# A change to a kernel

A Trainium2 kernel in Tile for eight cores. Each change is traced through the code before it is run; then its result is given, and at the end why.

## The inputs

From the reference program:

~~~python
D_MODEL = 2048
BATCH = 1
SEQ = 512
DEPTH = 2
N_REC = (DEPTH + 1) // 2
N_ATT = DEPTH // 2
RG_WIDTH = 2048
RG_HEADS = 8
RG_BLOCK = RG_WIDTH // RG_HEADS
CONV_WIDTH = 4
RG_C = 8.0
HG_HEADS = 16
HG_DK = 128
HG_DV = 128
HG_QK = HG_HEADS * HG_DK
HG_WIDTH = HG_HEADS * HG_DV
HG_CHUNK = 64
REC_IN = 2 * RG_WIDTH + 2 * HG_QK + 2 * HG_WIDTH
REC_OUT = RG_WIDTH + HG_WIDTH
REC_SPLITS = (RG_WIDTH, 2 * RG_WIDTH, 2 * RG_WIDTH + HG_QK,
              2 * RG_WIDTH + 2 * HG_QK, 2 * RG_WIDTH + 2 * HG_QK + HG_WIDTH)
ATT_HEADS = 8
ATT_DH = 128
ATT_QK = ATT_HEADS * 2 * ATT_DH
ATT_WIDTH = ATT_HEADS * 2 * ATT_DH
ATT_IN = 2 * ATT_QK + 2 * ATT_WIDTH
ATT_SPLITS = (ATT_QK, 2 * ATT_QK, 2 * ATT_QK + ATT_WIDTH)
ATT_BLOCK = 128
ROPE_DIM = ATT_DH // 4
ROPE_THETA = 500000.0
NORM_EPS = 1e-6
SUBLN_EPS = 1e-5
kernel_name = 'hybrid_rglru_hgrn2_diffattn'
_drawn_inputs = setup_float32
def setup_float32(seed: int = 0) -> dict:
    key = jax.random.key(0)
    ks = jax.random.split(key, 24)
    f32 = jnp.float32
    def nrm(k, shape, scale):
        return jax.random.normal(k, shape, f32) * scale
    u = jax.random.uniform(ks[10], (N_REC, RG_WIDTH), f32, 0.9, 0.999)
    a0 = u ** (1.0 / RG_C)
    rg_lambda = jnp.log(a0) - jnp.log1p(-a0)
    return {
        'x': nrm(ks[0], (BATCH, SEQ, D_MODEL), 1.0),
        'rec_norm': 1.0 + nrm(ks[1], (N_REC, D_MODEL), 0.01),
        'rec_w_in': nrm(ks[2], (N_REC, D_MODEL, REC_IN), D_MODEL ** -0.5),
        'rg_conv_w': nrm(ks[3], (N_REC, CONV_WIDTH, RG_WIDTH), CONV_WIDTH ** -0.5),
        'rg_conv_b': nrm(ks[4], (N_REC, RG_WIDTH), 0.01),
        'rg_w_gate_a': nrm(ks[5], (N_REC, RG_HEADS, RG_BLOCK, RG_BLOCK), RG_BLOCK ** -0.5),
        'rg_b_gate_a': nrm(ks[6], (N_REC, RG_WIDTH), 0.01),
        'rg_w_gate_x': nrm(ks[7], (N_REC, RG_HEADS, RG_BLOCK, RG_BLOCK), RG_BLOCK ** -0.5),
        'rg_b_gate_x': nrm(ks[8], (N_REC, RG_WIDTH), 0.01),
        'rg_lambda': rg_lambda,
        'hg_lb': nrm(ks[11], (N_REC, HG_QK), 0.5),
        'hg_out_norm': 1.0 + nrm(ks[12], (N_REC, HG_DV), 0.01),
        'rec_w_out': nrm(ks[13], (N_REC, REC_OUT, D_MODEL), REC_OUT ** -0.5),
        'att_norm': 1.0 + nrm(ks[14], (N_ATT, D_MODEL), 0.01),
        'att_w_in': nrm(ks[15], (N_ATT, D_MODEL, ATT_IN), D_MODEL ** -0.5),
        'att_q_norm': 1.0 + nrm(ks[16], (N_ATT, ATT_DH), 0.01),
        'att_k_norm': 1.0 + nrm(ks[17], (N_ATT, ATT_DH), 0.01),
        'att_lambda': nrm(ks[18], (N_ATT, 4, ATT_DH), 0.1),
        'att_sub_norm': 1.0 + nrm(ks[19], (N_ATT, 2 * ATT_DH), 0.01),
        'att_w_out': nrm(ks[20], (N_ATT, ATT_WIDTH, D_MODEL), ATT_WIDTH ** -0.5),
    }
def setup_float32(seed=0):
    import zlib
    import numpy as np
    out = dict(_drawn_inputs(seed))
    spreads = {}
    factors = {'rec_norm': 7.506,
     'rg_b_gate_a': 8.0,
     'rg_b_gate_x': 8.0,
     'hg_out_norm': 8.0,
     'att_norm': 8.0,
     'att_q_norm': 8.0,
     'att_k_norm': 8.0,
     'att_lambda': 2.699,
     'att_sub_norm': 8.0}
    for name, (base, spread) in spreads.items():
        noise = np.random.default_rng([zlib.crc32(name.encode()), seed]).standard_normal(out[name].shape)
        drawn = base * np.exp(spread * noise) if base else spread * noise
        out[name] = __import__('jax').numpy.asarray(drawn.astype(out[name].dtype))
    for name, factor in factors.items():
        out[name] = (out[name] * factor).astype(out[name].dtype)
    return out
def setup_inputs():
    return {k: jnp.asarray(v).astype(jnp.bfloat16) for k, v in setup_float32(0).items()}
~~~

## The kernel

This version passes the check below. Parts that the changes do not touch are left out, as marked.

~~~python
import math
import numpy as np
import concourse.bass as bass
from concourse.libnrt import PhysicalAddress, get_dma_mask_from_physical, logical_to_physical_core_id
from concourse import mybir
AF = mybir.ActivationFunctionType
OP = mybir.AluOpType
AX = mybir.AxisListType
BF = mybir.dt.bfloat16
F16 = mybir.dt.float16
F32 = mybir.dt.float32
U8 = mybir.dt.uint8
T = 512
D = 2048
GROUPS = [list(range(8))]
LAM_INIT = 0.8 - 0.6 * math.exp(-0.3)
HSCALE = 1.0 / 16.0
XSC = 64.0
def input_shard_spec():
    ax = ("core_a", "core_b", "hbm")
    return {
        "x": (None, ax, None),
# ... lines 23 to 33 left out
def _level_masks():
    s = np.arange(128)[:, None]
    ms = []
    h = 1
    while h <= 32:
        n = np.arange(64)[None, :] // h
        ms.append((s // (2 * h) == n) & ((s // h) % 2 == 0))
        h *= 2
    return np.concatenate(ms, 1).astype(np.uint8)
def _rope_tables():
    half = 16
    inv = 500000.0 ** (-np.arange(0, 32, 2, dtype=np.float64) / 32)
    ang = np.arange(T, dtype=np.float64)[:, None] * inv
    cos, sin = np.cos(ang), np.sin(ang)
    cc = np.concatenate([cos, cos], 1)
    ss = np.concatenate([-sin, sin], 1)
    tab = np.stack([cc, ss], 1)
    tab = tab.reshape(4, 128, 2, 32).transpose(1, 0, 2, 3)
    return np.ascontiguousarray(tab).astype(np.float32).reshape(128, 256)
def kernel(tc, ins, outs):
    import contextlib
    import ml_dtypes
    nc = tc.nc
    V, S, G, PE, SY = nc.vector, nc.scalar, nc.gpsimd, nc.tensor, nc.sync
    out = outs[0]
    x = ins["x"]
    ET = mybir.EngineType
    bf = ml_dtypes.bfloat16
    maskb = np.where(np.arange(128)[None, :] <= np.arange(128)[:, None], 0.0, -1e30).astype(np.float32)
    c_maskb = nc.inline_tensor(maskb.astype(bf), name="c_maskb")
    c_lvl = nc.inline_tensor(_level_masks(), name="c_lvl")
    c_rope = nc.inline_tensor(_rope_tables(), name="c_rope")
    with contextlib.ExitStack() as es:
        cst = es.enter_context(tc.tile_pool(name="cst", bufs=1))
        wp = es.enter_context(tc.tile_pool(name="wp", bufs=1))
        psA = es.enter_context(tc.tile_pool(name="psA", bufs=4, space=bass.MemoryType.PSUM))
        psB = es.enter_context(tc.tile_pool(name="psB", bufs=4, space=bass.MemoryType.PSUM))
        l0 = es.enter_context(contextlib.ExitStack())
        w0 = l0.enter_context(tc.tile_pool(name="w0", bufs=1))
        def mm_ps():
            return psA.tile([128, 512], F32, name="mm", tag="mm")
        def aux_ps(dt=F32, n=512):
            return psB.tile([128, n], dt, name="aux", tag="aux")
        wz = cst.tile([128, 512], BF, name="wz")
        V.memset(wz[:], 0.0)
        ident = cst.tile([128, 128], BF, name="ident")
        prow = cst.tile([16, 128], BF, name="prow")
        prow2 = cst.tile([128, 128], BF, name="prow2")
        lamrow = cst.tile([2, 128], BF, name="lamrow")
        xs = w0.tile([128, D], BF, name="xs", tag="s4", bufs=6)
# ... lines 84 to 87 left out
        ones_bf = cst.tile([128, 128], BF, name="ones_bf")
        V.memset(ones_bf[:], 1.0)
        V.memset(xs[64:128, :], 0.0)
        G.affine_select(out=ident[:], in_=ones_bf[:], pattern=[[-1, 128]], compare_op=OP.is_equal, fill=0.0, base=0, channel_multiplier=1)
# ... lines 92 to 94 left out
        def wload(name, gi, halves=1, w_t=None):
            if w_t is None:
                w_t = wp.tile([128, 16, 256], BF, name=f"w_{name}", tag="w8", bufs=6)
            v = w_in[0, :, bass.ds(pid * 256 + gi * 2048, 256)].rearrange("(k p) c -> p k c", p=128)
            n = 16 // halves
            for i in range(halves):
                SY.dma_start(out=w_t[:, i * n:(i + 1) * n, :], in_=v[:, i * n:(i + 1) * n, :])
            gw[name] = w_t
        w_f = wp.tile([128, 16, 256], BF, name="w_f", tag="w8", bufs=6)
        wf_v = w_in[0, :, bass.ds(pid * 256 + 3 * 2048, 256)].rearrange("(k p) c -> p k c", p=128)
        gw["f"] = w_f
        def wf_piece(i):
            SY.dma_start(out=w_f[:, 4 * i:4 * i + 4, :], in_=wf_v[:, 4 * i:4 * i + 4, :])
        S.dma_start(out=w_f[:, 0:4, :], in_=w_in[0, :, bass.ds(pida * 256 + 3 * 2048, 256)].rearrange("(k p) c -> p k c", p=128)[:, 0:4, :])
# ... lines 109 to 111 left out
        warmt = cst.tile([1, 1], F32, name="warmt")
        S.activation(warmt[:], ones_bf[0:1, 0:1], AF.Square)
        def vec_rows(r0, ap, n):
            SY.dma_start(out=prow2[r0:r0 + n, :], in_=ap)
        def load_rows():
            vec_rows(16, ins["rg_conv_w"][0, :, :].rearrange("t (m p) -> (t m) p", p=128), 8)
            vec_rows(24, ins["rg_conv_b"][0, :].rearrange("(m p) -> m p", p=128), 2)
            vec_rows(26, ins["rg_b_gate_a"][0, :].rearrange("(m p) -> m p", p=128), 2)
            vec_rows(28, ins["rg_b_gate_x"][0, :].rearrange("(m p) -> m p", p=128), 2)
            vec_rows(30, ins["hg_out_norm"][0:1, :], 1)
            vec_rows(31, ins["att_norm"][0, :].rearrange("(m p) -> m p", p=128), 2)
        NR = 33
        w_at = ins["att_w_in"]
        w_q = wp.tile([128, 16, 256], BF, name="w_q", tag="w8", bufs=6)
        wq_v = w_in[0, :, bass.ds(pid * 256 + 2 * 2048, 256)].rearrange("(k p) c -> p k c", p=128)
        identh = cst.tile([128, 128], F16, name="identh")
        V.tensor_copy(identh[:], ident[:])
        nhalf = cst.tile([128, 4], F32, name="nhalf")
        G.memset(nhalf[:], -0.5)
        def const_col(v, name):
            t_ = cst.tile([128, 1], F32, name=name)
            V.memset(t_[:], v)
            return t_
        splr = cst.tile([128, 128], BF, name="splr")
        V.memset(splr[:], 0.0)
        dg = cst.tile([128, 64], F16, name="dg")
# ... lines 138 to 143 left out
        def warm(n, w=512):
            for _ in range(n):
                wps = mm_ps()
                PE.matmul(wps[:, 0:w], lhsT=wz[:, 0:128], rhs=wz[:, 0:w], start=True, stop=True)
        class Coll:
            def __init__(self, dsts, extra=0, **kw):
                self.st = contextlib.ExitStack()
                self.cc = self.st.enter_context(tc.collective(replica_groups=GROUPS, shared_outs=list(dsts), sems=len(dsts) + extra, **kw))
                self.dsts = list(dsts)
                self.i = 0
            def send(self, src, pat="R p f -> S p R f", i=None, **kw):
                i = self.i if i is None else i
                d, s = self.dsts[i], self.cc.sems[i]
                if pat is None:
                    inc = self.cc.remote_dma_broadcast_einops(d, src, remote_sem=s, rearrange="R p (S f) -> S p R f")
                else:
                    inc = self.cc.remote_dma_broadcast_einops(d, src, remote_sem=s, repeat=pat, **kw)
                self.cc.wait_inc(s, inc, acquire=[d])
                self.i += 1
            def close(self):
                self.st.close()
        hTq = [wp.tile([128, 4096], F16, name=f"hT{i}", tag="h8", bufs=2) for i in range(2)]
        hTd = [w0.tile([128, 8, 512], F16, name=f"hTd{i}") for i in range(2)]
        xo = w0.tile([128, 8, 256], BF, name="xo", tag="s4", bufs=6)
        rsb = w0.tile([128, 8, 64], F16, name="rsb")
        XC = [(2 * c, 2 * c + 2) for c in range(8)]
        NXC = len(XC)
        def hTc(c):
            k0, k1 = XC[c]
            return hTq[k0 // 8][:, (k0 % 8) * 512:((k1 - 1) % 8 + 1) * 512].rearrange("p (r k t) -> p r k t", r=8, t=64)
        cx = Coll([hTc(c).rearrange("p r k t -> p r (k t)") for c in range(NXC)] + [rsb[:], xo[0:64, :, :]])
        def hT(k):
            for c, (k0, k1) in enumerate(XC):
                if k0 <= k < k1:
                    return hTc(c)[:, :, k - k0, :]
        warm(4)
        warm(2, 128)
        grec = cst.tile([128, 16], F32, name="grec")
        ss = cst.tile([64, 3], F32, name="ss")
        rstd = cst.tile([64, 1], F32, name="rstd")
        sq1 = w0.tile([64, 1024], BF, name="sq1", tag="mx", bufs=4)
        sq2 = w0.tile([64, 1024], BF, name="sq2", tag="mx", bufs=4)
        hs = w0.tile([128, 16, 64], F16, name="hs")
        tps = []
        def xT(c):
            k0, k1 = XC[c]
            tp = aux_ps(F32, 256)
            for k in range(k0, k1):
                PE.matmul(tp[:, (k - k0) * 64:(k - k0) * 64 + 64], lhsT=xs[:, k * 128:(k + 1) * 128], rhs=ident[:, 0:64], start=True, stop=True)
            tps.append(tp)
        def xsend(c):
            k0, k1 = XC[c]
            n = k1 - k0
            V.tensor_tensor(hs[:, k0:k1, :], tps[c][:, 0:n * 64].rearrange("p (q t) -> p q t", q=n), grec[:, k0:k1].unsqueeze(2).to_broadcast([128, n, 64]), OP.mult)
            cx.send(hs[:, k0:k1, :].rearrange("p k t -> p (k t)"))
        def wf_gate(i, k):
            S.activation(w_f[0:1, 4 * i, 0:1], hs[0:1, k, 0:1], AF.Copy)
            wf_piece(i)
        xT(0)
        xT(1)
        p_ps = aux_ps(BF, 128)
        PE.transpose(p_ps[:, 0:16], prow[0:16, :], ident[0:16, 0:16])
        V.tensor_scalar(grec[:], p_ps[:, 0:16], 1.0 / XSC, None, OP.mult)
        warm(2)
        xsend(0)
        xsend(1)
        for c in (2, 3):
            xT(c)
            xsend(c)
        wf_gate(2, 5)
        S.activation(sq1[:], xs[0:64, 0:1024], AF.Square, accum_out=ss[:, 0:1])
        S.activation(sq2[:, 0:576], xs[0:64, 1024:1600], AF.Square, accum_out=ss[:, 1:2])
        wf_gate(3, 7)
        S.activation(sq2[:, 576:1024], xs[0:64, 1600:2048], AF.Square, accum_out=ss[:, 2:3])
        warm(2)
        warm(1, 256)
        def f_chunk(c):
            k0, k1 = XC[c]
            for m in range(2):
                for k in range(k0, k1):
                    PE.matmul(f_ps[m][:].rearrange("p (r t) -> p r t", r=8), lhsT=gw["f"][:, k, m * 128:(m + 1) * 128], rhs=hT(k), start=(k == 0), stop=(k == 15))
        f_ps = [mm_ps() for _ in range(2)]
        f_chunk(0)
        for c in range(4, NXC):
            xT(c)
            xsend(c)
            if c == 5:
                ms = cst.tile([64, 1], F32, name="ms")
                V.reduce_sum(ms[:], ss[:], axis=AX.X)
                V.tensor_scalar(ms[:], ms[:], 1.0 / D, 1e-6, OP.mult, OP.add)
                G.tensor_tensor(rstd[:], ms[:], nhalf[0:64, 0:1], OP.pow)
        S.activation(w_q[0:1, 0, 0:1], hs[0:1, 15, 0:1], AF.Copy)
        SY.dma_start(out=w_q[:, 0:4, :], in_=wq_v[:, 0:4, :])
        S.activation(splr[0:2, :], lamrow[:], AF.Softplus, scale=-1.0)
        V.tensor_scalar(dg[0:64, :], ident[0:64, 0:64], rstd[:], XSC, OP.mult, OP.mult)
        rsl = cst.tile([128, 64], F16, name="rsl")
        def proj_cm(name, m, mid=None):
            ps = mm_ps()
            for k in range(16):
                if k == 8 and mid is not None:
                    mid()
                if name in ("f", "q"):
                    PE.matmul(ps[:].rearrange("p (r t) -> p r t", r=8), lhsT=gw[name][:, k, m * 128:(m + 1) * 128], rhs=hT(k), start=(k == 0), stop=(k == 15))
                else:
                    PE.matmul(ps[:], lhsT=gw[name][:, k, m * 128:(m + 1) * 128], rhs=hTd[k // 8][:, k % 8, :], start=(k == 0), stop=(k == 15))
            return ps
        def big(name, dt=F32):
            return w0.tile([128, 1024], dt, name=name, tag="s4", bufs=6)
        def half(m):
            return slice(m * 512, (m + 1) * 512)
        for c in range(1, NXC):
            f_chunk(c)
            if c == 4:
                rp = aux_ps(F32, 64)
                PE.matmul(rp[:, 0:64], lhsT=ones_bf[:], rhs=dg[:], start=True, stop=True)
                V.tensor_copy(rsl[:], rp[:, 0:64])
                cx.send(rsl[:])
                S.activation(w_q[0:1, 4, 0:1], rsl[0:1, 0:1], AF.Copy)
        Sall = w0.tile([128, 5248], F16, name="Sall")
        G.memset(xo[64:128, :, :], 0.0)
        G.memset(prow2[:], 0.0)
        for i in range(1, 4):
            SY.dma_start(out=w_q[:, 4 * i:4 * i + 4, :], in_=wq_v[:, 4 * i:4 * i + 4, :])
        gw["q"] = w_q
        lvlm = cst.tile([128, 6, 64], U8, name="lvlm")
# ... lines 269 to 271 left out
        wga = cst.tile([128, 2, 256], BF, name="wga")
        wgx = cst.tile([128, 2, 256], BF, name="wgx")
# ... lines 274 to 278 left out
        wo = wp.tile([128, 32, 256], BF, name="wo")
        SY.dma_start(out=wo[:, 0:16, :], in_=ins["rec_w_out"][0, 0:2048, :].rearrange("(k p) c -> p k c", p=128))
        SY.dma_start(out=wo[:, 16:32, :], in_=ins["rec_w_out"][0, 2048:4096, :].rearrange("(k p) c -> p k c", p=128))
        maskb_t = cst.tile([128, 128], BF, name="maskb_t")
        SY.dma_start(out=maskb_t[:], in_=c_maskb[:, :])
        rope = cst.tile([128, 4, 2, 32], F32, name="rope")
        SY.dma_start(out=rope[:], in_=c_rope[:, :].rearrange("p (a b c) -> p a b c", a=4, b=2))
        gqk = cst.tile([128, 2, 128], BF, name="gqk")
        for i, nm in enumerate(("att_q_norm", "att_k_norm")):
            SY.dma_start(out=gqk[:, i, :], in_=ins[nm][0, :].partition_broadcast(128))
        gsub = cst.tile([128, 256], BF, name="gsub")
        SY.dma_start(out=gsub[:], in_=ins["att_sub_norm"][0, :].partition_broadcast(128))
        alam = cst.tile([128, 4, 128], BF, name="alam")
        SY.dma_start(out=alam[:], in_=ins["att_lambda"][0, :, :].rearrange("a b -> (a b)").partition_broadcast(128).rearrange("p (a b) -> p a b", a=4))
        awo = wp.tile([128, 16, 256], BF, name="awo")
        SY.dma_start(out=awo[:], in_=ins["att_w_out"][0, :, :].rearrange("(k p) c -> p k c", p=128))
        Tt = big("Tt")
        KG = big("KG")
        rsf = rsb[:].rearrange("p r t -> p (r t)")
        def rscale(ps):
            t_ = w0.tile([128, 512], F32, name="cacc", tag="cacc", bufs=2)
            V.tensor_tensor(t_[:], ps[:], rsf, OP.mult)
            return t_
        def hdense(c):
            k0, k1 = XC[c]
            V.tensor_tensor(hTd[k0 // 8][:, k0 % 8:(k1 - 1) % 8 + 1, :].rearrange("p k (r t) -> p k r t", r=8), hTc(c).rearrange("p r k t -> p k r t"), rsb[:].unsqueeze(1).to_broadcast([128, k1 - k0, 8, 64]), OP.mult)
# ... lines 305 to 312 left out
        sp4 = cst.tile([128, 2], F32, name="sp4")
        sp4n = cst.tile([128, 2], F32, name="sp4n")
        qs = big("qs")
        QF = big("QF")
        qk = w0.tile([128, 1024], BF, name="qk", tag="mx", bufs=4)
# ... lines 318 to 328 left out
        p_ps2 = aux_ps(F32, 128)
        PE.matmul(p_ps2[:, 0:NR], lhsT=prow2[:], rhs=ident[:, 0:NR], start=True, stop=True)
        pc = cst.tile([128, NR], F32, name="pc")
        V.tensor_copy(pc[:], p_ps2[:, 0:NR])
        cw = lambda tap, m: pc[:, 16 + tap * 2 + m:17 + tap * 2 + m]
        cb = lambda m: pc[:, 24 + m:25 + m]
        hb = cst.tile([128, 4], F32, name="hb")
        V.tensor_scalar(hb[:], pc[:, 26:30], 0.5, None, OP.mult)
        gatt = cst.tile([128, 2], F32, name="gatt")
        V.tensor_scalar(gatt[:], pc[:, 31:33], HSCALE, None, OP.mult)
        cx.send(xs[0:64, :], pat=None)
        cx.close()
        man.close()
        man.enter_context(tc.manual_schedule(engines={ET.PE, ET.Activation, ET.Pool, ET.SP}))
# ... lines 343 to 345 left out
        dcol = w0.tile([128, 8], F32, name="dcol")
        def diag_level():
            dps = aux_ps(F32, 8)
            for b in range(8):
                PE.matmul(dps[:, b:b + 1], lhsT=qk[:, b * 128:b * 128 + 128], rhs=ones_bf[:, 0:1], start=True, stop=True)
            V.tensor_copy(dcol[:], dps[:])
        def diag_copy(b0, b1):
            for b in range(b0, b1):
                S.activation(Svb[:, b, 0:128], identh[:], AF.Copy, scale=dcol[:, b:b + 1])
        lv = {"T": Tt, "tn": 1024, "mx": None}
        def level_prep(h):
            n = 1024 // (2 * h)
            mx = w0.tile([128, 1024], BF, name="mxl", tag="mx", bufs=4)
            mv = mx[:].rearrange("p (n two h) -> p n two h", two=2, h=h)
            kv = KG[:].rearrange("p (n two h) -> p n two h", two=2, h=h)
            qv = QF[:].rearrange("p (n two h) -> p n two h", two=2, h=h)
            S.activation(mv[:, :, 0, :], kv[:, :, 0, :], AF.Copy)
            G.tensor_copy(mv[:, :, 1, :], qv[:, :, 1, :])
            if h < 256:
                Tcur, tn = lv["T"], lv["tn"]
                tv = Tcur[:, 0:tn].rearrange("p (n two) -> p n two", two=2)
                V.tensor_tensor(kv[:, :, 0, :], kv[:, :, 0, :], tv[:, :, 1:2].to_broadcast([128, n, h]), OP.mult)
                G.tensor_tensor(qv[:, :, 1, :], qv[:, :, 1, :], tv[:, :, 0:1].to_broadcast([128, n, h]), OP.mult)
                Tn = w0.tile([128, 512], F32, name="Tn", tag="Tn", bufs=2)
                V.tensor_tensor(Tn[:, 0:tn // 2].unsqueeze(2), tv[:, :, 0:1], tv[:, :, 1:2], OP.mult)
                lv["T"], lv["tn"] = Tn, tn // 2
            return mx
        def level_mm(h, mx):
            if h <= 64:
                nb = 64 // h
                mv = mx[:].rearrange("p (n two h) -> p n two h", two=2, h=h)
                ps = aux_ps()
                for b in range(8):
                    PE.matmul(ps[:, b * 64:b * 64 + 64].rearrange("p (n h) -> p n h", h=h), lhsT=mx[:, b * 128:b * 128 + 128], rhs=mv[:, b * nb:(b + 1) * nb, 1, :], start=True, stop=True)
                if h == 64:
                    V.tensor_copy(Svb[0:64, :, 64:128], ps[0:64, :].rearrange("p (b c) -> p b c", c=64))
                else:
                    idx = {1: 0, 2: 1, 4: 2, 8: 3, 16: 4, 32: 5}[h]
                    dst = Svb[:, :, 0:128].rearrange("p b (n two h) -> p b n two h", two=2, h=h)[:, :, :, 1, :]
                    msk = lvlm[:, idx, :].rearrange("p (n h) -> p n h", h=h).unsqueeze(1).to_broadcast([128, 8, nb, h])
                    V.copy_predicated(dst, msk, ps[:].rearrange("p (b n h) -> p b n h", n=nb, h=h))
            elif h == 128:
                ps = aux_ps()
                for b in range(4):
                    c0 = b * 256
                    PE.matmul(ps[:, b * 128:b * 128 + 128], lhsT=mx[:, c0:c0 + 128], rhs=mx[:, c0 + 128:c0 + 256], start=True, stop=True)
                V.tensor_copy(Sv1[:, :, 0:128], ps[:].rearrange("p (b c) -> p b c", c=128))
            else:
                for hd in range(2):
                    ps = aux_ps()
                    for i in range(2):
                        c0 = hd * 512 + i * 128
                        PE.matmul(ps[:, i * 256:i * 256 + 256], lhsT=mx[:, c0:c0 + 128], rhs=mx[:, hd * 512 + 256:hd * 512 + 512], start=True, stop=True)
                    dst = Sall[:, hd * 2560 + 256:hd * 2560 + 256 + 1024].rearrange("p (i c) -> p i c", c=512)[:, :, 0:256]
                    V.tensor_copy(dst, ps[:].rearrange("p (i c) -> p i c", i=2))
        pend = []
        hs = [1, 2, 4, 8, 16, 32, 64, 128, 256]
        def level_step():
            if pend:
                level_mm(*pend.pop(0))
            if hs:
                h = hs.pop(0)
                pend.append((h, level_prep(h)))
        xc = [w0.tile([128, 512], F16, name=f"xc{m}") for m in range(2)]
        def conv(m, ps):
            cacc = w0.tile([128, 512], F32, name="cacc", tag="cacc", bufs=2)
            S.activation(cacc[:], ps[:], AF.Identity, scale=cw(3, m), bias=cb(m))
            for sft in (1, 2):
                V.scalar_tensor_tensor(cacc[:, sft:], ps[:, 0:512 - sft], cw(3 - sft, m), cacc[:, sft:], OP.mult, OP.add)
            V.tensor_copy(xc[m][:, 0:3], cacc[:, 0:3])
            V.scalar_tensor_tensor(xc[m][:, 3:], ps[:, 0:509], cw(0, m), cacc[:, 3:], OP.mult, OP.add)
        def first_levels():
            diag_level()
            for _ in range(2):
                h = hs.pop(0)
                pend.append((h, level_prep(h)))
            diag_copy(0, 8)
            level_mm(*pend.pop(0))
        kg1 = w0.tile([128, 512], BF, name="kg1")
        S.activation(kg1[:], KG[:, half(1)], AF.Copy)
        level_step()
        G.tensor_tensor(qk[:, half(1)], qs[:, half(1)], kg1[:], OP.mult)
        ps = proj_cm("x", 0)
        conv(0, ps)
        ps = proj_cm("x", 1, mid=first_levels)
        conv(1, ps)
        level_step()
# ... lines 433 to 435 left out
        def gates(m):
            ps = mm_ps()
            for k in range(2):
                PE.matmul(ps[:], lhsT=wga[:, k, m * 128:(m + 1) * 128], rhs=xc[k][:], start=(k == 0), stop=(k == 1))
            S.activation(thr[:, half(m)], ps[:], AF.Tanh, scale=0.5, bias=hb[:, m:m + 1])
            ps = mm_ps()
            for k in range(2):
                PE.matmul(ps[:], lhsT=wgx[:, k, m * 128:(m + 1) * 128], rhs=xc[k][:], start=(k == 0), stop=(k == 1))
            S.activation(ix[:, half(m)], ps[:], AF.Tanh, scale=0.5, bias=hb[:, 2 + m:3 + m])
            S.activation(wt[:, half(m)], thr[:, half(m)], AF.Tanh, scale=sp4[:, m:m + 1], bias=sp4[:, m:m + 1])
            V.scalar_tensor_tensor(ix[:, half(m)], ix[:, half(m)], 1.0, xc[m][:], OP.add, OP.mult)
        YO = (2, 3, 0, 1)
        aw = {}
        def awload(name, gi, gate=None):
            w_t = wp.tile([128, 16, 256], BF, name=f"aw_{name}", tag="w8", bufs=6)
            if gate is not None:
                S.activation(w_t[0:1, 0, 0:1], gate, AF.Copy)
            src = w_at[0, :, bass.ds(pid * 256 + gi * 2048, 256)].rearrange("(k p) c -> p k c", p=128)
            for i in range(4):
                SY.dma_start(out=w_t[:, 4 * i:4 * i + 4, :], in_=src[:, 4 * i:4 * i + 4, :])
            aw[name] = w_t
        ya = [w0.tile([128, 512], F16, name=f"ya{m}") for m in range(2)]
        yb = [w0.tile([128, 512], F16, name=f"yb{m}") for m in range(2)]
        def recur(m):
            l1 = w0.tile([128, 512], F32, name="l1", tag="rgt", bufs=4)
            l2 = w0.tile([128, 512], F32, name="l2", tag="rgt", bufs=4)
            a_ = w0.tile([128, 512], F32, name="a_", tag="rgt", bufs=4)
            h_ = w0.tile([128, 512], F32, name="h_", tag="rgt", bufs=4)
# ... lines 464 to 472 left out
        sgr = [w0.tile([128, 512], F16, name=f"sgr{m}") for m in range(2)]
        sgh = [w0.tile([128, 512], F16, name=f"sgh{m}") for m in range(2)]
        ps = proj_cm("rg", 0, mid=level_step)
# ... lines 476 to 478 left out
        def mid_rg():
            level_step()
            gates(1)
        ps = proj_cm("rg", 1, mid=mid_rg)
# ... lines 483 to 485 left out
        yall = [wp.tile([128, 8, 512], F16, name=f"yall{i}", tag="w8", bufs=6) for i in range(4)]
# ... lines 487 to 498 left out
        vt = w0.tile([128, 2, 512], F16, name="vt")
        vps = {}
        def vproj(hd, j0, j1):
            if hd not in vps:
                vps[hd] = mm_ps()
            ps = vps[hd]
            for j in range(j0, j1):
                for k in range(16):
                    PE.matmul(ps[:, j * 128:j * 128 + 128], lhsT=hTd[k // 8][:, k % 8, j * 128:(j + 1) * 128], rhs=gw["v"][:, k, hd * 128:(hd + 1) * 128], start=(k == 0), stop=(k == 15))
            if j1 == 4:
                V.tensor_copy(vt[:, hd, :], ps[:])
        ops = [None, None]
        def av(hd):
            o_ps = mm_ps()
            for i in range(4):
                PE.matmul(o_ps[:, i * 128:512], lhsT=vt[:, hd, i * 128:(i + 1) * 128], rhs=Sall[:, hd * 2560 + i * 640:hd * 2560 + i * 512 + 512], start=(i == 0), stop=(i == 3))
            ops[hd] = o_ps
        def hgout(hd):
            o_ps = ops[hd]
            osq = w0.tile([128, 512], BF, name="osq", tag="osq", bufs=2)
            S.activation(osq[:], o_ps[:], AF.Square)
            ssp = aux_ps()
            PE.matmul(ssp[:], lhsT=ones_bf[:], rhs=osq[:], start=True, stop=True)
            rs = w0.tile([128, 512], F32, name="hrs", tag="hrs", bufs=2)
            S.activation(rs[:], ssp[:], AF.Ln, scale=1.0 / 128, bias=c_hgeps[:])
            S.activation(rs[:], rs[:], AF.Exp, scale=-0.5)
            V.tensor_tensor(rs[:], rs[:], sgh[hd][:], OP.mult)
            V.scalar_tensor_tensor(yb[hd][:], o_ps[:], pc[:, 30:31], rs[:], OP.mult, OP.mult)
            cy.send(yb[hd][:])
        vproj(0, 0, 4)
        vproj(1, 0, 2)
        av(0)
        vproj(1, 2, 3)
        hgout(0)
        vproj(1, 3, 4)
        xp = [mm_ps() for _ in range(2)]
        def resid(m):
            for r in range(8):
                PE.matmul(xp[m][:, r * 64:r * 64 + 64], lhsT=xo[:, r, m * 128:(m + 1) * 128], rhs=ident[:, 0:64], start=(r == 0), stop=False, skip_group_check=True)
        def oproj(pi, m, stop=False, r0=0, r1=8):
            for r in range(r0, r1):
                k = (16 if pi < 2 else 0) + 2 * r + (pi % 2)
                PE.matmul(xp[m][:], lhsT=wo[:, k, m * 128:(m + 1) * 128], rhs=yall[pi][:, r, :], start=False, stop=(stop and r == 7), skip_group_check=True)
        h1u = [cst.tile([128, 512], F16, name=f"h1u{m}") for m in range(2)]
        x1b = [cst.tile([128, 512], BF, name=f"x1b{m}") for m in range(2)]
        x1q = [cst.tile([128, 512], BF, name=f"x1q{m}") for m in range(2)]
        h1a = [wp.tile([128, 8, 512], F16, name=f"h1a{i}", tag="h8", bufs=2) for i in range(2)]
        ssl = cst.tile([128, 4], F32, name="ssl")
        ss8 = cst.tile([128, 8, 4], F32, name="ss8")
        HC = (512, 256)
        def x1_post(m):
            for c0 in range(0, 512, HC[m]):
                V.tensor_scalar(h1u[m][:, c0:c0 + HC[m]], xp[m][:, c0:c0 + HC[m]], gatt[:, m:m + 1], None, OP.mult)
                ch.send(h1u[m][:, c0:c0 + HC[m]])
            S.activation(x1q[m][:], xp[m][:], AF.Square)
            S.activation(x1b[m][:], xp[m][:], AF.Copy)
        resid(0)
        oproj(YO[0], 0, r1=4)
        av(1)
        oproj(YO[0], 0, r0=4)
        hgout(1)
        oproj(YO[1], 0)
        resid(1)
        oproj(YO[0], 1)
        oproj(YO[2], 0)
        oproj(YO[1], 1, r1=4)
        oproj(YO[3], 0, stop=True)
        awload("k", 1, gate=yall[YO[3]][0:1, 0, 0:1])
        cy.close()
        ch = Coll([h1a[0][:], h1a[1][:, :, 0:256], h1a[1][:, :, 256:512], ss8[:]])
        x1_post(0)
        oproj(YO[1], 1, r0=4)
        oproj(YO[2], 1)
        oproj(YO[3], 1, stop=True)
        x1_post(1)
        l0.close()
        w1 = es.enter_context(tc.tile_pool(name="w1", bufs=1))
# ... lines 576 to 578 left out
        def qkproj(i, j, r0=0, r1=8):
            if i == 0:
                qk_ps[j] = mm_ps()
            for r in range(r0, r1):
                k = 2 * r + i
                lh = h1a[i][:, r, j * 128:(j + 1) * 128]
                first, last = (i == 0 and r == 0), (i == 1 and r == 7)
                PE.matmul(qk_ps[j][:, 0:256], lhsT=lh, rhs=aw["q"][:, k, :], start=first, stop=last, skip_group_check=True)
                PE.matmul(qk_ps[j][:, 256:512], lhsT=lh, rhs=aw["k"][:, k, :], start=False, stop=last, skip_group_check=True)
        ms1 = w1.tile([128, 4], F32, name="ms1")
        epsq = w1.tile([128, 4], F32, name="epsq")
        rs16 = w1.tile([128, 4], F32, name="rs16")
        hrs = w1.tile([128, 4], F32, name="hrs1")
        def stats():
            V.reduce_sum(ms1[:], ss8[:].rearrange("p r f -> p f r"), axis=AX.X)
            V.tensor_scalar(ms1[:], ms1[:], 1.0 / D, 1e-6, OP.mult, OP.add)
            V.tensor_scalar(epsq[:], ms1[:], 1e-6 * HSCALE * HSCALE, None, OP.mult)
            G.tensor_tensor(rs16[:], ms1[:], nhalf[:], OP.pow)
        def stats2():
            V.tensor_scalar(rs16[:], rs16[:], 1.0 / HSCALE, None, OP.mult)
            V.tensor_scalar(hrs[:], rs16[:], 0.5, None, OP.mult)
        qkT = w1.tile([128, 4, 512], F16, name="qkT")
        qscale = 128 ** -0.5
        sqvt, r4t, qnt, att, attnT, yy, ot, rot, pt, lt, gpt, tht = ({} for _ in range(12))
        def sq(j):
            sqvt[j] = w1.tile([128, 512], F32, name="sqv", tag="sqv", bufs=2)
            S.activation(sqvt[j][:], qk_ps[j][:], AF.Square)
        def n1(j):
            r4 = r4t[j] = w1.tile([128, 4], F32, name="r4", tag="r4", bufs=2)
            V.reduce_sum(r4[:], sqvt[j][:].rearrange("p (a b) -> p a b", a=4), axis=AX.X)
            V.tensor_scalar(r4[:], r4[:], 1.0 / 128, epsq[:, j:j + 1], OP.mult, OP.add)
            S.activation(r4[:], r4[:], AF.Ln)
            S.activation(r4[:], r4[:], AF.Exp, scale=-0.5)
        def n2(j):
            r4 = r4t[j]
            qn = qnt[j] = w1.tile([128, 4, 128], F16, name="qn", tag="qn", bufs=2)
            for i in range(4):
                V.scalar_tensor_tensor(qn[:, i, :], qk_ps[j][:, i * 128:(i + 1) * 128], r4[:, i:i + 1], gqk[:, i // 2, :], OP.mult, OP.mult)
            rA = w1.tile([128, 4, 32], F32, name="rA", tag="rA", bufs=2)
            rB = w1.tile([128, 4, 32], F32, name="rB", tag="rB", bufs=2)
            ccb = rope[:, j, 0:1, :].to_broadcast([128, 4, 32])
            V.tensor_tensor(rA[:], qn[:, :, 0:32], ccb, OP.mult)
            V.tensor_tensor(rB[:, :, 0:16], qn[:, :, 16:32], rope[:, j, 1:2, 0:16].to_broadcast([128, 4, 16]), OP.mult)
            V.tensor_tensor(rB[:, :, 16:32], qn[:, :, 0:16], rope[:, j, 1:2, 16:32].to_broadcast([128, 4, 16]), OP.mult)
            V.tensor_tensor(qn[:, :, 0:32], rA[:], rB[:], OP.add)
        def qk_T(j):
            tp = aux_ps(F16, 512)
            for i in range(4):
                PE.transpose(tp[:, i * 128:(i + 1) * 128], qnt[j][:, i, :], identh[:])
            S.activation(qkT[:, :, j * 128:(j + 1) * 128], tp[:].rearrange("p (a b) -> p a b", a=4), AF.Copy)
        def scores(j):
            n = (j + 1) * 128
            pt[j], lt[j] = [], []
            for i in range(2):
                sc = aux_ps()
                PE.matmul(sc[:, 0:n], lhsT=qkT[:, i, j * 128:(j + 1) * 128], rhs=qkT[:, 2 + i, 0:n], start=True, stop=False)
                PE.matmul(sc[:, j * 128:n], lhsT=ident[:], rhs=maskb_t[:], start=False, stop=True)
                nm = w1.tile([128, 1], F32, name="nm", tag="nm", bufs=4)
                V.reduce_max(nm[:], sc[:, 0:n], axis=AX.X)
                V.tensor_scalar(nm[:], nm[:], -qscale, None, OP.mult)
                p_ = w1.tile([128, 512], F16, name="p_", tag="p_", bufs=4)
                l_ = w1.tile([128, 1], F32, name="l_", tag="l_", bufs=4)
                S.activation(p_[:, 0:n], sc[:, 0:n], AF.Exp, scale=qscale, bias=nm[:], accum_out=l_[:])
                pt[j].append(p_)
                lt[j].append(l_)
        def comb(j):
            n = (j + 1) * 128
            pr, lr = pt[j], lt[j]
            V.reciprocal(lr[0][:], lr[0][:])
            V.tensor_scalar(pr[0][:, 0:n], pr[0][:, 0:n], lr[0][:], None, OP.mult)
            V.reciprocal(lr[1][:], lr[1][:])
            V.tensor_tensor(lr[1][:], lr[1][:], nlam[:], OP.mult)
            at = att[j] = w1.tile([128, 512], F16, name="at", tag="at", bufs=2)
            V.scalar_tensor_tensor(at[:, 0:n], pr[1][:, 0:n], lr[1][:], pr[0][:, 0:n], OP.mult, OP.add)
        def at_T(j):
            n = (j + 1) * 128
            tp = aux_ps(F16, 512)
            for kb in range(j + 1):
                PE.transpose(tp[:, kb * 128:(kb + 1) * 128], att[j][:, kb * 128:(kb + 1) * 128], identh[:])
            aT = attnT[j] = w1.tile([128, 512], F16, name=f"aT{j}")
            S.activation(aT[:, 0:n], tp[:, 0:n], AF.Copy)
        va = w1.tile([128, 4, 256], F16, name="va")
        Gt = w1.tile([128, 4, 256], F16, name="Gt")
        def hproj(name, j):
            ps = mm_ps()[:, 0:256]
            for k2 in range(16):
                i, r = k2 // 8, k2 % 8
                PE.matmul(ps, lhsT=h1a[i][:, r, j * 128:(j + 1) * 128], rhs=aw[name][:, 2 * r + i, :], start=(k2 == 0), stop=(k2 == 15))
            return ps
        def vj(j):
            ps = hproj("v", j)
            S.activation(va[:, j, :], ps, AF.Copy, scale=rs16[:, j:j + 1])
        def gj(j):
            ps = gpt[j] = hproj("g", j)
            tht[j] = w1.tile([128, 256], F32, name="th", tag="th", bufs=2)
            S.activation(tht[j][:], ps, AF.Tanh, scale=hrs[:, j:j + 1])
        def gate(j):
            gx = w1.tile([128, 256], F32, name="gx", tag="gx", bufs=2)
            V.scalar_tensor_tensor(gx[:], gpt[j], hrs[:, j:j + 1], gsl[:], OP.mult, OP.mult)
            V.scalar_tensor_tensor(Gt[:, j, :], tht[j][:], 1.0, gx[:], OP.add, OP.mult)
        y1a = [wp.tile([128, 2, 8, 256], F16, name=f"y1a{i}", tag="w8", bufs=6) for i in range(2)]
        def pv(j):
            o_ps = ot[j] = aux_ps(F32, 256)
            for kb in range(j + 1):
                PE.matmul(o_ps[:, 0:256], lhsT=attnT[j][:, kb * 128:(kb + 1) * 128], rhs=va[:, kb, :], start=(kb == 0), stop=(kb == j))
            osq = w1.tile([128, 256], F32, name="osq1", tag="osq1", bufs=2)
            so = w1.tile([128, 1], F32, name="so", tag="so", bufs=2)
            S.activation(osq[:], o_ps[:, 0:256], AF.Square, accum_out=so[:])
            V.tensor_scalar(so[:], so[:], 1.0 / 256, 1e-5, OP.mult, OP.add)
            ro = rot[j] = w1.tile([128, 1], F32, name="ro", tag="ro", bufs=2)
            G.tensor_tensor(ro[:], so[:], nhalf[:, 0:1], OP.pow)
        def yj(j):
            y_ = yy[j] = w1.tile([128, 256], F16, name="y_", tag="y_", bufs=2)
            V.scalar_tensor_tensor(y_[:], ot[j][:, 0:256], rot[j][:], Gt[:, j, :], OP.mult, OP.mult)
        yTl = []
        def y_T(j):
            tp = aux_ps(F16, 256)
            for m in range(2):
                PE.transpose(tp[:, m * 128:(m + 1) * 128], yy[j][:, m * 128:(m + 1) * 128], identh[:])
            yT = w1.tile([128, 256], F16, name="yT", tag="yT", bufs=4)
            V.tensor_copy(yT[:], tp[:, 0:256])
            if j < 3:
                cf.send(yT[:], i=j)
            else:
                for m in range(2):
                    cf.send(yT[:, m * 128:m * 128 + 128], i=(3, 9)[m], local_sem=cf.cc.sems[10 + m])
                yTl.append(yT)
        fos = {}
        def fproj(j, c0, c1):
            ps = mm_ps()
            ms_ = [m for m in range(2) if c0 < (m + 1) * 128 and c1 > m * 128]
            for i, m in enumerate(ms_):
                PE.matmul(ps[:, i * 128:i * 128 + 128], lhsT=x1b[m][:, j * 128:(j + 1) * 128], rhs=ident[:], start=(i == 0), stop=False, skip_group_check=True)
            for i in range(16):
                r, m = i % 8, i // 8
                k = 2 * r + m
                PE.matmul(ps[:, 0:c1 - c0], lhsT=y1a[j // 2][:, j % 2, r, m * 128:(m + 1) * 128], rhs=awo[:, k, c0:c1], start=False, stop=(i == 15), skip_group_check=True)
            return ps
        def final(j):
            if j == 0:
                fo = w1.tile([128, 256], BF, name="fo", tag="fo", bufs=1)[:]
            else:
                fo = fin[j // 2][:, j % 2, 0, :]
            fos[j] = fo
            if j < 3:
                ps = fproj(j, 0, 256)
                if j == 0:
                    V.tensor_copy(fo, ps[:, 0:256])
                else:
                    S.activation(fo, ps[:, 0:256], AF.Copy)
            else:
                for m in range(2):
                    ps = fproj(j, m * 128, m * 128 + 128)
                    V.tensor_copy(fo[:, m * 128:m * 128 + 128], ps[:, 0:128])
            if j == 0:
                cf.send(fo, i=4)
        def store(j):
            SY.dma_start(out=out[0, j * 128:(j + 1) * 128, :], in_=fin[j // 2][:, j % 2].rearrange("p r c -> p (r c)"))
        def to_rank0(own, early=False):
            for arm in tc.SwitchCoreId([ET.Pool, ET.SP]):
                base = arm.logical - arm.logical % 8
                phys = [logical_to_physical_core_id(base + r, arm.node_id_4) for r in range(8)]
                masks = [get_dma_mask_from_physical(p, phys[0]) for p in phys]
                r = arm.logical % 8
                assert phys[r] == arm.pa.phys, (phys, arm.pa)
                dst = PhysicalAddress.from_phys(phys[0])
                for n, j, c0, c1, last in own:
                    if r > 0:
                        cf.cc.remote_dma(fin[j // 2][:, j % 2, r, c0:c1], fos[j][:, c0:c1], remote_sem=cf.cc.sems[n], pid=dst.pnc, routing_id=dst.rid, dma_engine_mask=masks[r], local_sem=cf.cc.sems[12] if early else None)
                    else:
                        cf.cc.wait_inc(cf.cc.sems[n], sum(bin(m).count("1") for m in masks[1:]), acquire=[fd[n - 4]])
                        if last:
                            store(j)
                if r > 0 and not early:
                    cf.cc.wait_inc(cf.cc.sems[12], bin(masks[r]).count("1"), acquire_for_writing=[fos[1]], block_collective=True)
        qkproj(0, 0)
        st_ps = aux_ps(F32, 4)
# ... lines 756 to 760 left out
        nlam = cst.tile([128, 1], F32, name="nlam")
        lprod = cst.tile([128, 2, 128], F32, name="lprod")
        lsum = cst.tile([128, 2], F32, name="lsum")
# ... lines 764 to 769 left out
        gsl = cst.tile([128, 256], F32, name="gsl")
# ... lines 771 to 798 left out
        fin = [wp.tile([128, 2, 8, 256], BF, name=f"fin{i}", tag="w8", bufs=6) for i in range(2)]
# ... lines 800 to 805 left out
        qk_T(2)
        comb(1)
        n2(3)
        S.preload_act_table_set("exp_and_others")
        vj(1)
        at_T(1)
        scores(2)
        gj(0)
        qk_T(3)
        gate(0)
        comb(2)
        pv(0)
        vj(2)
        scores(3)
        yj(0)
        at_T(2)
        gj(1)
        y_T(0)
        pv(1)
        gate(1)
        comb(3)
        yj(1)
        vj(3)
        gj(2)
        y_T(1)
        at_T(3)
        gate(2)
        pv(2)
        yj(2)
        final(0)
        y_T(2)
        gj(3)
        pv(3)
        gate(3)
        yj(3)
        final(1)
        store(0)
        to_rank0([(5, 1, 0, 256, True)], early=True)
        y_T(3)
        final(2)
        final(3)
        man.close()
        to_rank0([(6, 2, 0, 256, True), (7, 3, 0, 128, False), (8, 3, 128, 256, True)])
        for m in range(2):
            cf.cc.wait_inc(cf.cc.sems[10 + m], nc.gpsimd.remote_dma_broadcast_local_sem_inc, acquire_for_writing=[yTl[0][:, m * 128:m * 128 + 128]], block_collective=True)
        cf.close()
~~~

## The check

Each version is built for the chip and then run in the instruction-level simulator with its race detector on. The run must end, and the outputs must be finite and agree with the reference within bounds. A version can fail by a data race, a semaphore race, a deadlock, NaN or inf, wrong values, a read of memory that it has not written, or a refusal by the build. The simulator fills memory that was never written with NaN and refuses most reads of bytes that still belong to an earlier tile. Tile gives a tile its slot at its first write; tiles of one tag take their slots in the order in which the code first writes them, while other ready work may be reordered; a deadlock over slots is found when the kernel is built.

## Change 1, to the kernel above

~~~diff
--- before.py
+++ after.py
@@ -59,7 +59,7 @@
     x = ins["x"]
     ET = mybir.EngineType
     bf = ml_dtypes.bfloat16
-    maskb = np.where(np.arange(128)[None, :] <= np.arange(128)[:, None], 0.0, -1e30).astype(np.float32)
+    maskb = np.where(np.arange(-384, 128)[None, :] <= np.arange(128)[:, None], 0.0, -1e30).astype(np.float32)
     c_maskb = nc.inline_tensor(maskb.astype(bf), name="c_maskb")
     c_lvl = nc.inline_tensor(_level_masks(), name="c_lvl")
     c_rope = nc.inline_tensor(_rope_tables(), name="c_rope")
@@ -164,14 +164,16 @@
                 self.st.close()
         hTq = [wp.tile([128, 4096], F16, name=f"hT{i}", tag="h8", bufs=2) for i in range(2)]
         hTd = [w0.tile([128, 8, 512], F16, name=f"hTd{i}") for i in range(2)]
-        xo = w0.tile([128, 8, 256], BF, name="xo", tag="s4", bufs=6)
+        xo = w0.tile([128, 8, 128], BF, name="xo")
+        xt = w0.tile([128, 16, 64], BF, name="xt")
+        xog = w0.tile([128, 2, 8, 64], F32, name="xog")
         rsb = w0.tile([128, 8, 64], F16, name="rsb")
         XC = [(2 * c, 2 * c + 2) for c in range(8)]
         NXC = len(XC)
         def hTc(c):
             k0, k1 = XC[c]
             return hTq[k0 // 8][:, (k0 % 8) * 512:((k1 - 1) % 8 + 1) * 512].rearrange("p (r k t) -> p r k t", r=8, t=64)
-        cx = Coll([hTc(c).rearrange("p r k t -> p r (k t)") for c in range(NXC)] + [rsb[:], xo[0:64, :, :]])
+        cx = Coll([hTc(c).rearrange("p r k t -> p r (k t)") for c in range(NXC)] + [rsb[:], xo[:]])
         def hT(k):
             for c, (k0, k1) in enumerate(XC):
                 if k0 <= k < k1:
@@ -196,6 +198,9 @@
             n = k1 - k0
             V.tensor_tensor(hs[:, k0:k1, :], tps[c][:, 0:n * 64].rearrange("p (q t) -> p q t", q=n), grec[:, k0:k1].unsqueeze(2).to_broadcast([128, n, 64]), OP.mult)
             cx.send(hs[:, k0:k1, :].rearrange("p k t -> p (k t)"))
+        def xcopy(c):
+            k0, k1 = XC[c]
+            V.tensor_copy(xt[:, k0:k1, :], tps[c][:, 0:(k1 - k0) * 64].rearrange("p (q t) -> p q t", t=64))
         def wf_gate(i, k):
             S.activation(w_f[0:1, 4 * i, 0:1], hs[0:1, k, 0:1], AF.Copy)
             wf_piece(i)
@@ -210,6 +215,8 @@
         for c in (2, 3):
             xT(c)
             xsend(c)
+        for c in range(4):
+            xcopy(c)
         wf_gate(2, 5)
         S.activation(sq1[:], xs[0:64, 0:1024], AF.Square, accum_out=ss[:, 0:1])
         S.activation(sq2[:, 0:576], xs[0:64, 1024:1600], AF.Square, accum_out=ss[:, 1:2])
@@ -232,6 +239,8 @@
                 V.reduce_sum(ms[:], ss[:], axis=AX.X)
                 V.tensor_scalar(ms[:], ms[:], 1.0 / D, 1e-6, OP.mult, OP.add)
                 G.tensor_tensor(rstd[:], ms[:], nhalf[0:64, 0:1], OP.pow)
+        for c in range(4, NXC):
+            xcopy(c)
         S.activation(w_q[0:1, 0, 0:1], hs[0:1, 15, 0:1], AF.Copy)
         SY.dma_start(out=w_q[:, 0:4, :], in_=wq_v[:, 0:4, :])
         S.activation(splr[0:2, :], lamrow[:], AF.Softplus, scale=-1.0)
@@ -260,7 +269,6 @@
                 cx.send(rsl[:])
                 S.activation(w_q[0:1, 4, 0:1], rsl[0:1, 0:1], AF.Copy)
         Sall = w0.tile([128, 5248], F16, name="Sall")
-        G.memset(xo[64:128, :, :], 0.0)
         G.memset(prow2[:], 0.0)
         for i in range(1, 4):
             SY.dma_start(out=w_q[:, 4 * i:4 * i + 4, :], in_=wq_v[:, 4 * i:4 * i + 4, :])
@@ -279,7 +287,7 @@
         wo = wp.tile([128, 32, 256], BF, name="wo")
         SY.dma_start(out=wo[:, 0:16, :], in_=ins["rec_w_out"][0, 0:2048, :].rearrange("(k p) c -> p k c", p=128))
         SY.dma_start(out=wo[:, 16:32, :], in_=ins["rec_w_out"][0, 2048:4096, :].rearrange("(k p) c -> p k c", p=128))
-        maskb_t = cst.tile([128, 128], BF, name="maskb_t")
+        maskb_t = cst.tile([128, 512], BF, name="maskb_t")
         SY.dma_start(out=maskb_t[:], in_=c_maskb[:, :])
         rope = cst.tile([128, 4, 2, 32], F32, name="rope")
         SY.dma_start(out=rope[:], in_=c_rope[:, :].rearrange("p (a b c) -> p a b c", a=4, b=2))
@@ -336,7 +344,7 @@
         V.tensor_scalar(hb[:], pc[:, 26:30], 0.5, None, OP.mult)
         gatt = cst.tile([128, 2], F32, name="gatt")
         V.tensor_scalar(gatt[:], pc[:, 31:33], HSCALE, None, OP.mult)
-        cx.send(xs[0:64, :], pat=None)
+        cx.send(xt[:].rearrange("p k t -> p (k t)"), pat=None)
         cx.close()
         man.close()
         man.enter_context(tc.manual_schedule(engines={ET.PE, ET.Activation, ET.Pool, ET.SP}))
@@ -532,13 +540,12 @@
         hgout(0)
         vproj(1, 3, 4)
         xp = [mm_ps() for _ in range(2)]
-        def resid(m):
-            for r in range(8):
-                PE.matmul(xp[m][:, r * 64:r * 64 + 64], lhsT=xo[:, r, m * 128:(m + 1) * 128], rhs=ident[:, 0:64], start=(r == 0), stop=False, skip_group_check=True)
+        for m in range(2):
+            V.tensor_scalar(xog[:, m], xo[:, :, m * 64:m * 64 + 64], gatt[:, m:m + 1], None, OP.mult)
         def oproj(pi, m, stop=False, r0=0, r1=8):
             for r in range(r0, r1):
                 k = (16 if pi < 2 else 0) + 2 * r + (pi % 2)
-                PE.matmul(xp[m][:], lhsT=wo[:, k, m * 128:(m + 1) * 128], rhs=yall[pi][:, r, :], start=False, stop=(stop and r == 7), skip_group_check=True)
+                PE.matmul(xp[m][:], lhsT=wo[:, k, m * 128:(m + 1) * 128], rhs=yall[pi][:, r, :], start=(pi == YO[0] and r == 0), stop=(stop and r == 7), skip_group_check=True)
         h1u = [cst.tile([128, 512], F16, name=f"h1u{m}") for m in range(2)]
         x1b = [cst.tile([128, 512], BF, name=f"x1b{m}") for m in range(2)]
         x1q = [cst.tile([128, 512], BF, name=f"x1q{m}") for m in range(2)]
@@ -548,17 +555,15 @@
         HC = (512, 256)
         def x1_post(m):
             for c0 in range(0, 512, HC[m]):
-                V.tensor_scalar(h1u[m][:, c0:c0 + HC[m]], xp[m][:, c0:c0 + HC[m]], gatt[:, m:m + 1], None, OP.mult)
+                V.scalar_tensor_tensor(h1u[m][:, c0:c0 + HC[m]], xp[m][:, c0:c0 + HC[m]], gatt[:, m:m + 1], xog[:, m].rearrange("p r t -> p (r t)")[:, c0:c0 + HC[m]], OP.mult, OP.add)
                 ch.send(h1u[m][:, c0:c0 + HC[m]])
-            S.activation(x1q[m][:], xp[m][:], AF.Square)
-            S.activation(x1b[m][:], xp[m][:], AF.Copy)
-        resid(0)
+            V.tensor_tensor(x1b[m][:].rearrange("p (r t) -> p r t", t=64), xp[m][:].rearrange("p (r t) -> p r t", t=64), xo[:, :, m * 64:m * 64 + 64], OP.add)
+            S.activation(x1q[m][:], x1b[m][:], AF.Square)
         oproj(YO[0], 0, r1=4)
         av(1)
         oproj(YO[0], 0, r0=4)
         hgout(1)
         oproj(YO[1], 0)
-        resid(1)
         oproj(YO[0], 1)
         oproj(YO[2], 0)
         oproj(YO[1], 1, r1=4)
@@ -631,14 +636,13 @@
             pt[j], lt[j] = [], []
             for i in range(2):
                 sc = aux_ps()
-                PE.matmul(sc[:, 0:n], lhsT=qkT[:, i, j * 128:(j + 1) * 128], rhs=qkT[:, 2 + i, 0:n], start=True, stop=False)
-                PE.matmul(sc[:, j * 128:n], lhsT=ident[:], rhs=maskb_t[:], start=False, stop=True)
+                PE.matmul(sc[:, 0:n], lhsT=qkT[:, i, j * 128:(j + 1) * 128], rhs=qkT[:, 2 + i, 0:n], start=True, stop=True)
                 nm = w1.tile([128, 1], F32, name="nm", tag="nm", bufs=4)
-                V.reduce_max(nm[:], sc[:, 0:n], axis=AX.X)
-                V.tensor_scalar(nm[:], nm[:], -qscale, None, OP.mult)
+                ns = w1.tile([128, 512], F32, name="ns", tag="ns", bufs=3)
+                V.tensor_tensor_reduce(ns[:, 0:n], sc[:, 0:n], maskb_t[:, 512 - n:512], -qscale, 3.0e38, OP.add, OP.min, nm[:])
                 p_ = w1.tile([128, 512], F16, name="p_", tag="p_", bufs=4)
                 l_ = w1.tile([128, 1], F32, name="l_", tag="l_", bufs=4)
-                S.activation(p_[:, 0:n], sc[:, 0:n], AF.Exp, scale=qscale, bias=nm[:], accum_out=l_[:])
+                S.activation(p_[:, 0:n], ns[:, 0:n], AF.Exp, scale=-1.0, bias=nm[:], accum_out=l_[:])
                 pt[j].append(p_)
                 lt[j].append(l_)
         def comb(j):
@@ -704,24 +708,26 @@
                     cf.send(yT[:, m * 128:m * 128 + 128], i=(3, 9)[m], local_sem=cf.cc.sems[10 + m])
                 yTl.append(yT)
         fos = {}
-        def fproj(j, c0, c1):
+        def fproj(j, c0, c1, mid=None):
             ps = mm_ps()
             ms_ = [m for m in range(2) if c0 < (m + 1) * 128 and c1 > m * 128]
             for i, m in enumerate(ms_):
                 PE.matmul(ps[:, i * 128:i * 128 + 128], lhsT=x1b[m][:, j * 128:(j + 1) * 128], rhs=ident[:], start=(i == 0), stop=False, skip_group_check=True)
             for i in range(16):
+                if i == 12 and mid is not None:
+                    mid()
                 r, m = i % 8, i // 8
                 k = 2 * r + m
                 PE.matmul(ps[:, 0:c1 - c0], lhsT=y1a[j // 2][:, j % 2, r, m * 128:(m + 1) * 128], rhs=awo[:, k, c0:c1], start=False, stop=(i == 15), skip_group_check=True)
             return ps
-        def final(j):
+        def final(j, mid=None):
             if j == 0:
                 fo = w1.tile([128, 256], BF, name="fo", tag="fo", bufs=1)[:]
             else:
                 fo = fin[j // 2][:, j % 2, 0, :]
             fos[j] = fo
             if j < 3:
-                ps = fproj(j, 0, 256)
+                ps = fproj(j, 0, 256, mid)
                 if j == 0:
                     V.tensor_copy(fo, ps[:, 0:256])
                 else:
@@ -812,8 +818,8 @@
         scores(2)
         gj(0)
         qk_T(3)
+        comb(2)
         gate(0)
-        comb(2)
         pv(0)
         vj(2)
         scores(3)
@@ -835,13 +841,12 @@
         final(0)
         y_T(2)
         gj(3)
+        gate(3)
         pv(3)
-        gate(3)
         yj(3)
-        final(1)
+        final(1, mid=lambda: y_T(3))
         store(0)
         to_rank0([(5, 1, 0, 256, True)], early=True)
-        y_T(3)
         final(2)
         final(3)
         man.close()
~~~

### Trace

**Step 1. Hunks in order.**
- `maskb` becomes 128x512.
- `xo` leaves tag `s4` and shrinks to [128,8,128]. New `w0` tiles are `xt` [128,16,64] BF and `xog` [128,2,8,64] F32. The last `cx` destination is `xo[:]`.
- `xcopy(c)` reads `tps[c]` into `xt`. It runs for 0..3 after `xsend(3)`, and for 4..7 after `xsend(7)`.
- The memset of `xo[64:128]` goes.
- `maskb_t` becomes [128,512].
- `cx.send` takes `xt` in place of `xs`.
- `resid` goes and `xog` is computed on Vector. `oproj` gets a real `start`. `x1_post` adds `xog` and `xo`.
- `scores` drops the mask matmul and uses `tensor_tensor_reduce` with new tile `ns` (`bufs=3`, `w1`).
- `fproj`/`final` get `mid`. `comb(2)`, `gate(3)` and `y_T(3)` move.

**Step 2. Mask slices.** Column c of `maskb` stands for key offset c-384. Columns 0..383 are 0 in every row, and 384..511 are the causal block. For j=0, `maskb_t[:, 384:512]` is causal. For j=1, 256:512 is 128 zeros and then causal. For j=3 it is all 512. Each matches the old mask on `sc[:, j*128:n]`. The DMA shapes are both 128x512.

**Step 3. Transposed residual.** `tps[c]` holds `xs` transposed, feature p by 64 tokens, through an identity. `xt[p,k,t]` is therefore feature k*128+p. The flat 1024 columns split "(S f)" into f=128, so core S gets k=2S and 2S+1. Its `xo[p,R,m*64+t]` is feature S*256+m*128+p of rank R's token t. The old `resid` produced the same numbers in `xp[m][:, r*64+t]`. The bf16 values come back exactly.

**Step 4. Does anything read unwritten `xo` or `xt`?** The eight copies cover all 16 k of `xt`. The source now has 128 partitions, so all of `xo` arrives and the removed memset covered bytes that no longer exist apart. `self.cc.wait_inc(s, inc, acquire=[d])` precedes the readers. Destination index 9 is still last: eight chunks, `rsl`, then `xt`.

**Step 5. Four `aux` banks in the opening.** The tiles are tp0, tp1, `p_ps`, tp2, tp3. tp0..tp2 stay live until their `xcopy`. Can tp3 be written? `p_ps` is last read by the `grec` operation, before `xsend(0)`, and slots come from a free pool, so tp3 takes that bank. All four are then full. `xcopy(0..3)` stand before `xT(4)` and free them. tp4..tp7 fill four again, and `xcopy(4..7)` stand before `rp`. No cycle follows in code order.

**Step 6. `xp` accumulation.** `YO[0]` is 2. For m=0, `oproj(YO[0], 0, r1=4)` issues r=0 with start true on the full 512 columns. The r0=4 call has r≥4, hence false. For m=1, the first writer is `oproj(YO[0], 1)`, r=0. Later pi values are 3, 0 and 1, all with false starts. Each bank is cleared once, by its first matmul. The stop stays in `YO[3]`, r=7.

**Step 7. `x1_post`.** `h1u = xp*gatt + xo*gatt`, which equals the old product. `xog[:, m]` is 8x64 and flattens to 512; slices 0:512, or 0:256 and 256:512, fit. Each Vector instruction has one PSUM tensor, `xp[m]`, and the other input in SBUF. `x1b` is `xp+xo` as bf16. `x1q` now squares the rounded `x1b`, a relative change of bf16 size averaged over the row. That is small.

**Step 8. Softmax.** `ns = -qscale*(sc+mask)`, with the minimum taken from a start of 3.0e38, so `nm = -qscale*max`. The exponential is exp(-ns+nm) = exp(qscale*s - qscale*max). A masked entry has `ns` near 8.8e28, whose exponential is 0. The operands are one PSUM F32 and one SBUF bf16. `ns` has three slots, and each is freed by the `S.activation` of its own trip, which never needs a later `ns`. The score matmul, now a single one, has start and stop both true.

**Step 9. Moves at the end.** `yj(3)` stands before `final(1, mid=...)`, so `yy[3]` has its writer ahead. The transposes land in an `aux` bank while the `mm` bank accumulates. The other bank's clear does not touch it, because `first_mm` clears only its own 2 KiB bank, as the Trainium skill's PSUM page states. `cf.send` for i=3 and 9 comes before `to_rank0`, and no rank's send waits on rank 0's store. `gate(3)` needs `gj(3)`, which precedes it. `comb(2)` needs `scores(2)`, also ahead.

**Step 10. SBUF space.** `xo` no longer uses `s4`, but `s4` keeps `bufs=6` at 4096 bytes, so nothing is given back. The additions are `xo` 2048, `xt` 2048, `xog` 4096 and `maskb_t` 768, or 8960 bytes per partition. The sum while `w0` is open, from printed tiles only:
- `wp`: `w8` 6*8192=49152, `h8` 16384, `wo` 16384, `awo` 8192. Sum 90112.
- `w0` before: `s4` 24576, `hTd` 16384, `rsb` 1024, `mx` 8192, `hs` 2048, `Sall` 10496, `cacc` 4096, `dcol` 32, `Tn` 4096, `xc` 2048, `kg1` 1024, `rgt` 8192, `ya`/`yb` 4096, `sgr`/`sgh` 4096, `vt` 2048, `osq` 2048, `hrs` 4096. Sum 98592.
- `cst` before: `wz` 1024; `ident`, `prow`, `prow2`, `lamrow`, `ones_bf`, `identh`, `splr` 7*256=1792; `dg` and `rsl` 256; `lvlm` 384; `wga`/`wgx` 2048; `maskb_t` 256; `rope` 1024; `gqk` and `gsub` 1024; `alam` 1024; `h1u`, `x1b`, `x1q` 6144; `ss8` 128; `lprod` 1024; `gsl` 1024; `pc` 160; `grec` 64; twelve small tiles of 32, 384. Sum 17760.

The total before is 206464. After, it is 206464+8960 = 215424. Left-out lines can only add.

**Step 11. Against what limit?** The Trainium skill's SBUF page gives 224 KiB active less 16 KiB of descriptor scratch, about 208 KiB or 212992 bytes. The old total leaves 6528 bytes and fits. The new one is 2432 over. Could `w1` or a closed pool lend space? `l0.close()` comes after all `w0` tiles, and `wp` and `cst` stay open throughout, so these sums coexist. The `ns` tiles (6144) sit in the much smaller `w1` and do not matter.

**Step 12. Weighing.** The arithmetic, slot order, waits and operands close. The printed tiles alone pass the usable space after the change, and that would be met at build, before any run. The doubt is whether the scratch reserve in this build is the full 16 KiB. With a smaller one the version would be expected to pass, its riskiest access being `xcopy` holding all four `aux` banks, closed by the copies standing before `xT(4)`. The forecast is a refusal for lack of SBUF space.

Verdict before the run: the build refuses it (chance of passing: 42 in 100).

### Result

The version was refused by the build.

~~~text
ValueError: Not enough space for pool "w0" with 104.28125 kb per partition, max_allocated=0 in MemoryType.SB. There was 101.65625 kb per partition left
Pool allocated at kernel.py:87
~~~

## Trying a fix

Steps 10 and 11 found it: their `w0` sum, 98592 plus 8192, is exactly the message's 104.28125 kb, against 101.65625 left. Another 2688 bytes must go. `xog` fits one 4096-byte `s4` slot, and no printed line uses another `s4` tile after its first write.

~~~diff
--- before.py
+++ after.py
@@ -167,5 +167,5 @@
         xo = w0.tile([128, 8, 128], BF, name="xo")
         xt = w0.tile([128, 16, 64], BF, name="xt")
-        xog = w0.tile([128, 2, 8, 64], F32, name="xog")
+        xog = w0.tile([128, 2, 8, 64], F32, name="xog", tag="s4", bufs=6)
         rsb = w0.tile([128, 8, 64], F16, name="rsb")
         XC = [(2 * c, 2 * c + 2) for c in range(8)]
~~~

`w0` drops by 4096 bytes to 100.28125 kb, 1.375 kb under the limit. The new risk is a wait for an `s4` slot: `xog` is written last of the tag, and the earlier tiles' uses stand before it in code order, so no cycle is seen. The refusal may have hidden a fault elsewhere in this broad change, such as the operands of `tensor_tensor_reduce` or the moved `y_T(3)` sends. Chance of passing: 80 in 100.

The patched version passed the check.

The run confirms that moving `xog` into an `s4` slot brings the pools within the space, and that the rest of the change passes; the patched version was not run on a chip. The patch cures the fault and keeps every part of the change. It gives up the independence of `xog`: its write may now wait for an `s4` slot. Storing `xog` as BF or F16 instead would save only 2048 bytes, not enough alone.

## Why change 1 failed

Pools that are open together must fit in the bytes of one partition, and a tag reserves its slots whether or not all are used. The message shows the space left for `w0`, and the Trainium skill's SBUF page gives about 208 KiB usable. Before the change `xo` lived in an `s4` slot, so it cost `w0` nothing beyond the tag's `bufs=6`.

On a chip. The build refuses this version, so no program exists and nothing reaches a chip.

The trace in hindsight. The forecast was right, and steps 10 and 11 decided it.

Step 11 is off in two numbers. "The new one is 2432 over" should be 2688, and "The old total leaves 6528 bytes" should be 6272. Both miss 256 bytes. The `w0` sum is exact, so they lie outside it, likely in left-out lines of `cst`, though a limit slightly under 212992 would look the same; step 10 had noted that such lines "can only add".

The doubt in step 12 about the scratch reserve is settled as far as it matters: the space left was too small for `w0`. The failing version never ran, but the patched version keeps the lines that steps 2 to 9 trace, apart from where `xog` is stored, and it passed.

To carry over. When a change takes a tile out of a shared tag or adds tiles to a nearly full SBUF, add up every open pool in bytes per partition against the usable 208 KiB. A tag whose `bufs` stays the same gives nothing back when one of its users leaves, unless that one was its largest; a new tile no larger than the slots can join the tag where the uses that free a slot stand before its first write.
